# A change to a kernel

A Trainium2 kernel in raw Bass. Each change is traced through the code before it is run; then its result is given, and at the end why.

## The inputs

From the reference program:

~~~python
D_MODEL = 1024
BATCH = 1
SEQ = 1024
DEPTH = 2
GRID_W = 64
CTX_LEN = 256
HEAD_DIM = 64
ROPE_THETA = 10000.0
EPS = 1e-6
ATTN_SCALE = HEAD_DIM ** -0.5
Q_BLOCK = 128
ATT_WIDTH = D_MODEL // 2
ATT_HEADS = ATT_WIDTH // HEAD_DIM
ATT_KV_HEADS = ATT_HEADS // 4
ATT_GROUP = ATT_HEADS // ATT_KV_HEADS
ATT_KV_WIDTH = ATT_KV_HEADS * HEAD_DIM
POOL_WINDOWS = (2, 4, 8, 16)
POOL_WIDTH = D_MODEL // 4
POOL_GROUP_DIM = POOL_WIDTH // len(POOL_WINDOWS)
NA_WIDTH = D_MODEL // 4
NA_HEADS = NA_WIDTH // HEAD_DIM
NA_KH_MAX = 8
NA_KW = 16
MIX_WIDTH = ATT_WIDTH + POOL_WIDTH + NA_WIDTH
IN_SPLITS = (ATT_WIDTH, ATT_KV_WIDTH, ATT_KV_WIDTH, ATT_WIDTH,
             POOL_WIDTH, POOL_WIDTH,
             NA_WIDTH, NA_WIDTH, NA_WIDTH, NA_WIDTH)
IN_OFFSETS = tuple(int(o) for o in np.cumsum((0,) + IN_SPLITS))
IN_WIDTH = IN_OFFSETS[-1]
SPLIT_POINTS = IN_OFFSETS[1:-1]
DEPTH_2 = 1
CHUNK = 64
PLE_DIM = 256
FOX_HEADS = 8
FOX_HEAD_DIM = 64
RWKV_HEADS = 8
DECAY_LORA = 64
def setup_inputs(seed=0):
    out = dict(first_inputs(seed))
    for name, value in second_inputs(seed + 1).items():
        if name != "x":
            out[name + "_2"] = value
    return out
def setup_inputs(seed=0):
    import zlib
    import numpy as np
    out = dict(_drawn_inputs(seed))
    spreads = {}
    factors = {'att_q_gain': 8.0,
     'att_k_gain': 8.0,
     'pool_scale': 3.705,
     'na_q_gain': 8.0,
     'na_k_gain': 8.0,
     'na_rpb': 8.0,
     'k_k_2': 3.84,
     'gn_g_2': 4.255,
     'gn_b_2': 22.029,
     'g_ple_2': 200.0,
     'g_ffn_2': 3.304,
     'conv_b_2': 3.218,
     'p_2': 8.0,
     'w_ple_gate_2': 8.0,
     'w_ple_up_2': 8.0}
    for name, (base, spread) in spreads.items():
        noise = np.random.default_rng([zlib.crc32(name.encode()), seed]).standard_normal(out[name].shape)
        drawn = base * np.exp(spread * noise) if base else spread * noise
        out[name] = __import__('jax').numpy.asarray(drawn.astype(out[name].dtype))
    for name, factor in factors.items():
        out[name] = (out[name] * factor).astype(out[name].dtype)
    return out
~~~

## The kernel

This version passes the check below. Parts that the changes do not touch are left out, as marked.

~~~python
from contextlib import ExitStack
import concourse.bass as bass
import numpy as np
from concourse import mybir
ACT = mybir.ActivationFunctionType
ALU = mybir.AluOpType
AX_X = mybir.AxisListType.X
F32 = mybir.dt.float32
F32R = mybir.dt.float32r
P = 128
D = 1024
KD = D // P
SEQ = 1024
CTX = 256
TOK = SEQ + CTX
HD = 64
# ... lines 17 to 28 left out
CHUNK = 64
D_FF = 2816
FF_TILES = D_FF // P
FOX_TILES = 4
C_LOW = 32
R_TILES = 4
R_ALL = 3 * R_TILES + 2
R_HEADS = 2 * R_TILES
N_CHUNKS = SEQ // CHUNK
LEVELS = 6
GN_EPS = 64e-5
DECAY_RATE = float(np.exp(-0.5))
def constants():
# ... lines 42 to 67 left out
    i, tt = np.arange(P)[:, None] % CHUNK, np.arange(CHUNK)[None]
# ... lines 69 to 94 left out
class Counter:
    def __init__(self, eng, sem):
        self.eng, self.sem, self.n = eng, sem, 0
    def done(self, ins):
        self.n = self.n + 1
        ins.then_inc(self.sem, 1)
        self.eng.wait_ge(self.sem, self.n)
class Program:
    def __init__(self, nc, ins, out, stack):
        self.nc, self.ins, self.out, self.stack = nc, ins, out, stack
        self.acc = stack.enter_context(nc.psum_tensor("acc", [P, 2, 3 * BANK], F32))
        self.aux = stack.enter_context(nc.psum_tensor("aux", [P, 2, BANK], F32))
# ... lines 107 to 115 left out
    def pair(self, st, name, shape, side="left"):
        return (self.sbuf(st, name + "_hi", shape, F32R, side), self.sbuf(st, name + "_lo", shape, F32R, side))
    def sem(self, name):
        self.names += 1
        self.semaphores.append(self.nc.alloc_semaphore(f"{name}_{self.names}"))
        return self.semaphores[-1]
# ... lines 122 to 141 left out
    def __init__(self, pg, st, nk, ahead=None):
# ... lines 143 to 155 left out
    def __init__(self, pg, st, nk, tiles, raw=None, side="left", extra=()):
        self.pg, self.tiles, self.extra = pg, tiles, extra
# ... lines 158 to 211 left out
    for b, halves in ((0, (w.half_loaded, w.loaded[0])), (1, (w.loaded[1],))):
# ... lines 213 to 234 left out
def multiply(pg, pe, w, rhs, acc, chunks, nk, acc_ready, acc_free, n, turns=1, maker=None, beside=None):
# ... lines 236 to 297 left out
def gemm_store(pg, w_of, n, rhs, z, chunks, nk=KD, func=None, loads=()):
# ... lines 299 to 328 left out
def gemm_residual(pg, cn, w_of, n, rhs, x, parts, nk, store=None, squares=None, maker_in=None, beside_in=None, x_source=None, ahead=None, following=None, late=False):
# ... lines 330 to 459 left out
        self.pg, self.cn, self.x, self.h, self.gain, self.u, self.rstd_all = pg, cn, x, h, gain, u, rstd_all
# ... lines 461 to 473 left out
        nc, pg = self.pg.nc, self.pg
# ... lines 475 to 480 left out
        nc, pg = self.pg.nc, self.pg
# ... lines 482 to 507 left out
def part_tiles(pg, tiles, dst, loads=()):
# ... lines 509 to 530 left out
def head_norm(pg, cn, jobs, width, rope):
    nc, I = pg.nc, pg.ins
# ... lines 533 to 535 left out
    with ExitStack() as st:
# ... lines 537 to 544 left out
        rot_ready, rot_used, level_ready, done = pg.sem("rot_ready"), pg.sem("rot_used"), pg.sem("level_ready"), pg.sem("done")
        with nc.Block() as block:
# ... lines 547 to 589 left out
            def _(dve):
# ... lines 591 to 597 left out
                def turn(j):
                    z, gain = jobs[j]
                    dve.wait_ge(rot_ready, j + 1)
                    if j >= 1:
                        dve.wait_ge(done, j)
# ... lines 603 to 605 left out
                    nc.vector.tensor_tensor(z[:, 0:SEQ], level[:], turned[:], ALU.add).then_inc(done, 1)
# ... lines 607 to 613 left out
                if rope:
                    dve.wait_ge(done, n)
            if rope:
                @block.gpsimd
                def _(pool):
                    for j, (z, gain) in enumerate(jobs):
                        pool.wait_ge(normed, j + 1)
                        if j >= 1:
                            pool.wait_ge(done, j)
# ... lines 623 to 626 left out
def pair_attention(pg, cn, pairs, q_cols, totals, ring, first_idle, beside=None, mask=None, parts=None):
# ... lines 628 to 632 left out
    for p, pair in enumerate(pairs):
        first_exp.append(len(exps))
        for q0, qn, tiles in pair.blocks:
# ... lines 636 to 658 left out
    at = 2 * len(exps)
    for b in reversed(range(len(blocks))):
        first, last, p, q0, qn = blocks[b]
        at = min(at - 1, 2 * first - 3)
# ... lines 663 to 699 left out
    with ExitStack() as st:
# ... lines 701 to 724 left out
        halves = (slice(0, HD), slice(HD, P))
# ... lines 726 to 734 left out
        with nc.Block() as block:
# ... lines 736 to 827 left out
            def _(act):
                def prep(p, i):
                    pair, b, cols = pairs[p], p % 2, slice(0, pairs[p].q.shape[-1])
                    if i == 0 and p >= 2:
                        act.wait_ge(scored, first_exp[p - 1])
                    hh, rows = i // 2 % 2, halves[i // 2 % 2]
                    if p == 0 and i >= 2:
                        return
                    if i < 4:
                        dst = qs[rows, b, hh, cols] if i % 2 == 0 else q2[0:HD, b, hh, cols]
                        nc.scalar.copy(dst, pair.q[rows]).then_inc(q_rounded, 1)
                    else:
                        nc.scalar.copy(ks[halves[i % 2], b, hh, :], pair.k[rows]).then_inc(k_rounded, 1)
                def copy_row(b):
                    first, last, p, q0, qn = blocks[b]
                    act.wait_ge(row_made, b + 1)
                    nc.scalar.copy(q2[HD:HD + 1, p % 2, :, q0:q0 + qn], pg.aux[0:1, :, 0:qn]).then_inc(row_copied, 1)
# ... lines 845 to 875 left out
            def _(dve):
                def first_copies():
                    pair, cols, rows = pairs[0], slice(0, pairs[0].q.shape[-1]), halves[1]
                    for hh in range(2 if own_keys else 0):
                        for half in range(2):
                            nc.vector.tensor_copy(ks[halves[half], 0, hh, :], pair.k[halves[hh]]).then_inc(first_copied, 1)
                    nc.vector.tensor_copy(qs[rows, 0, 1, cols], pair.q[rows]).then_inc(first_copied, 1)
                    nc.vector.tensor_copy(q2[0:HD, 0, 1, cols], pair.q[rows]).then_inc(first_copied, 1)
                def part_pair(p, hh):
                    pair, b, cols, rows, other = pairs[p], p % 2, slice(0, pairs[p].q.shape[-1]), halves[hh], halves[1 - hh]
# ... lines 886 to 889 left out
                    nc.vector.tensor_tensor(qs[other, b, hh, cols], pair.q[rows], full(qs[rows, b, hh, cols]), ALU.subtract).then_inc(q_parted, 1)
                    if own_keys:
# ... lines 892 to 895 left out
                        nc.vector.tensor_tensor(k2[0:HD, b, hh, :], pair.k[rows], full(ks[rows, b, hh, :]), ALU.subtract).then_inc(k_parted, 1)
# ... lines 897 to 947 left out
            def _(pool):
                pool_rounded, pool_parted = pg.sem("pool_rounded"), pg.sem("pool_parted")
                n_parted = 0
                if own_keys:
                    pool.wait_ge(first_copied, 6)
                    nc.gpsimd.memset(full(k2[HD:HD + 1]), 1.0).then_inc(ones_made, 1)
                    pool.wait_ge(ones_made, 1)
                for e in sorted(pool_adds):
# ... lines 956 to 973 left out
                    for b in part_after.get(e, ()):
# ... lines 975 to 977 left out
                        nc.gpsimd.tensor_tensor(hi, out, pg.ones[:].to_broadcast([P, qn]), ALU.mult).then_inc(pool_rounded, 1)
# ... lines 979 to 982 left out
def attention_operands(pg, cn, l, mix, na, v_tok, k_twice, k_rest, table, inner, gates_in):
    nc, I = pg.nc, pg.ins
# ... lines 985 to 996 left out
    with ExitStack() as st:
# ... lines 998 to 1007 left out
        with nc.Block() as block:
# ... lines 1009 to 1062 left out
            def _(act):
                for i in range(2):
                    for half in range(2):
# ... lines 1066 to 1068 left out
                        nc.scalar.copy(k_twice[half * HD:(half + 1) * HD, i, :], k[i * HD:(i + 1) * HD]).then_inc(rounded, 1)
# ... lines 1070 to 1077 left out
            def _(dve):
                across = lambda m: m[:].unsqueeze(1).to_broadcast([P, NA_SLOTS, GRID_W])
                nc.vector.memset(full(k_rest[HD:HD + 1]), 1.0).then_inc(rest_cleared, 1)
# ... lines 1081 to 1100 left out
def neighbour_attention(pg, cn, units, v_of, pooling_in, ahead):
    nc = pg.nc
    n = len(units)
    rows = (slice(0, HD), slice(HD, P))
    groups, by_dve, by_act, before = [], [], [], [0]
    for i, (p, qb, pieces, bias, tiles) in enumerate(units):
# ... lines 1107 to 1113 left out
    with ExitStack() as st:
# ... lines 1115 to 1117 left out
        ctx_max, neg_max, sums, inv_sums = (pg.sbuf(st, k, [P, 2, 2]) for k in ("ctx_max", "neg_max", "sums", "inv_sums"))
# ... lines 1119 to 1132 left out
        with nc.Block() as block:
# ... lines 1134 to 1182 left out
            def _(dve):
                step = Counter(dve, own)
# ... lines 1185 to 1271 left out
class Modulation:
    def __init__(self, pg, cn, rows, l, mod, given, groups, slots, banks):
        self.pg, self.cn, self.rows, self.l, self.mod, self.groups, self.slots, self.banks = pg, cn, rows, l, mod, groups, slots, banks
# ... lines 1275 to 1284 left out
        tiles = self.pg.ins["w_mod"][self.l, first:first + 4].rearrange("t p k n -> p t k n")
# ... lines 1286 to 1296 left out
    def keep(self, act, i):
        act.wait_ge(self.acc_ready, i + 1)
        self.pg.nc.scalar.copy(self.rows[:, i, :], self.banks[i % 2][:, 0:P]).then_inc(self.copied, 1)
    def turn(self, pe, i):
        pe.wait_ge(self.copied, i + 1)
        self.pg.nc.tensor.transpose(self.banks[i % 2][:, P:2 * P], self.rows[:, i, :], self.cn["ident"][:]).then_inc(self.turned, 1)
# ... lines 1303 to 1308 left out
    def scales(self, dve, after):
        dve.wait_ge(self.added, after)
        step = Counter(dve, self.own)
# ... lines 1312 to 1315 left out
    nc, I = pg.nc, pg.ins
# ... lines 1317 to 1409 left out
class Pooling:
    def __init__(self, pg, st, l, z, out, parts):
        self.pg, self.l, self.z, self.out = pg, l, z, out
# ... lines 1413 to 1429 left out
    def sync(self, sp):
        I, l = self.pg.ins, self.l
# ... lines 1432 to 1434 left out
        for g in range(4):
            h = g % 2 * HD
            sp.dma_start(self.wts[h:h + HD, g // 2, h:h + HD], I["pool_w"][l, g]).then_inc(self.loaded, 16)
    def begin(self, pool):
        self.pg.nc.gpsimd.memset(self.wts[:], 0.0).then_inc(self.cleared, 1)
        self.step = Counter(pool, self.own)
    def advance(self, pool, first, last):
        g, z, step = self.pg.nc.gpsimd, self.z, self.step
        for kind, tile, i in self.plan[first:last]:
# ... lines 1444 to 1459 left out
            else:
# ... lines 1461 to 1465 left out
                else:
                    done = g.tensor_tensor(z[:, tile, s0:s0 + n], mid, z[:, tile, s0:s0 + n], ALU.subtract)
# ... lines 1468 to 1479 left out
def project(pg, cn, l, x, h, mix, na, pool_z, spare, square_parts, mod, gain_x, gain_c, gates_dram, weights, opened):
    nc, I = pg.nc, pg.ins
    last = l == DEPTH - 1
    narrow = MAIN if last else BOTH
    tiles = [(t, mix[:, t], narrow if t < 4 else BOTH) for t in range(6)]
# ... lines 1485 to 1506 left out
        at = s - n_first
# ... lines 1508 to 1528 left out
    with ExitStack() as st:
# ... lines 1530 to 1552 left out
        with nc.Block() as block:
            @block.sync
            def _(sp):
# ... lines 1556 to 1560 left out
                for i, g in enumerate(("att_q_gain", "att_k_gain", "na_q_gain", "na_k_gain")):
                    for half in range(2):
                        sp.dma_start(gains[half * HD:(half + 1) * HD, i:i + 1], I[g][l]).then_inc(small, 16)
# ... lines 1564 to 1735 left out
        self.pg, self.tiles, self.h, self.gates_dram, self.loads = pg, tiles, dst, gates_dram, loads
# ... lines 1737 to 1781 left out
def first_block(pg, cn, x_dram, arena, square_parts, after):
    nc, I = pg.nc, pg.ins
    gates_dram = nc.dram_tensor("mixer_gates", (P, KD, TOK), F32, kind="Internal").ap()
    with ExitStack() as both:
# ... lines 1786 to 1792 left out
        at = 14 * TOK
# ... lines 1794 to 1802 left out
        def next_in(st):
            rows = arena[:, 3 * TOK:3 * TOK + 6 * P].rearrange("p (g n) -> p g n", n=P)
# ... lines 1805 to 1849 left out
        pair_attention(pg, cn, [query_pair(p) for p in range(4)], SEQ + q_ctx * P, [by_head(5), total[:]], 4, 12 if last else 4, by_head(4))
# ... lines 1851 to 2038 left out
def forgetting_attention(pg, cn, q, k, v_tok, c_parts, minus_c, minus_row, causal, parts):
    n_tiles = SEQ // P
    with ExitStack() as st:
        total = pg.sbuf(st, "total", [P, 2, BANK])
        def forgetting_pair(p):
# ... lines 2044 to 2054 left out
            return Pair(q[:, p, :], maxima, blocks, lambda t, hh: v_tok[:, t, (2 * p + hh) * HD:(2 * p + hh + 1) * HD], k=k[:, p, :],
                        bias=lambda t, hh: minus_c[:, t, 2 * p + hh:2 * p + hh + 1])
        pair_attention(pg, cn, [forgetting_pair(p) for p in range(FOX_TILES)], SEQ,
                       [k[:, 0, :].rearrange("p (h n) -> p h n", h=2), total[:]], 3, 24, mask=causal[:, 1, :], parts=parts)
def branches(pg, cn, x, x_store, ahead, names, cols, ops, tail, end_decay, minus_c, drams):
    nc, I = pg.nc, pg.ins
    gates_dram, qk_dram, v_dram, c_dram, bonus_dram = drams
    H = 2 * FOX_TILES
# ... lines 2063 to 2120 left out
    with ExitStack() as st:
        hi, lo = pg.pair(st, "h", [P, KD, SEQ])
        raw_w = pg.sbuf(st, "weights", [P, 2, KD, P])
        pairs = [(ahead.hi, ahead.lo), pg.pair(st, "weights", [P, 2, KD, P])]
        w_hi, w_lo = pairs[1]
        ones = pg.ones[:].to_broadcast([P, KD * P]).rearrange("p (k n) -> p k n", n=P)
# ... lines 2127 to 2129 left out
        bonus, rstd_of = tail[:, 0:BANK], [tail[:, b * BANK:(b + 1) * BANK] for b in (1, 2)]
# ... lines 2131 to 2133 left out
        w_forget = tail[:, 3 * BANK:3 * BANK + KD * H].rearrange("p (k h) -> p k h", h=H)
        keep_mu, gains = (tail[:, 3 * BANK + at:3 * BANK + at + n_cols] for at, n_cols in ((KD * H, R_ALL), (KD * H + R_ALL, 2)))
        forget_bias = tail[0:H, 3 * BANK + KD * H + R_ALL + 2:3 * BANK + KD * H + R_ALL + 3]
        forget_hi, forget_lo = pg.pair(st, "w_forget", [P, KD, H])
# ... lines 2138 to 2170 left out
        small_loads += [(gains[half * HD:(half + 1) * HD, i:i + 1], I[g][0]) for half in range(2) for i, g in enumerate(("g_qnorm_2", "g_knorm_2"))]
        small_loads += [(w_forget, I["w_forget"]), (forget_bias, I["b_f_2"])]
        late_loads = [(low_up[half * HD:(half + 1) * HD, :], I[name][0]) for half, name in enumerate(("w_decay_up_2", "w_aaa_up_2"))]
        late_loads += [(running, I["c_running"][:, 0:BANK])]
        n_small = 16 * len(small_loads)
        with nc.Block() as block:
# ... lines 2177 to 2247 left out
            def _(pe):
                def norm():
# ... lines 2250 to 2263 left out
                    for c in range(2):
# ... lines 2265 to 2267 left out
                        if c == 0:
                            pe.wait_ge(x_inverted, 1)
                            for h in range(2):
                                for t in range(BANK // P):
                                    mm = nc.tensor.matmul(pg.aux[:, h, t * P:(t + 1) * P], pg.rstd[:, 4 * h + t:4 * h + t + 1].to_broadcast([P, P]),
                                                          cn["ident"][:], start=True, stop=True)
                                mm.then_inc(x_spread, 1)
                for kind, i in order:
# ... lines 2276 to 2301 left out
                    elif kind == "low":
# ... lines 2303 to 2309 left out
                        for b in range(2):
                            rows = slice(b * HD, (b + 1) * HD)
                            mm = nc.tensor.matmul(extra[b], low_up[rows, p * P:(p + 1) * P], part(3 * R_TILES, half)[rows], start=True, stop=True)
# ... lines 2313 to 2342 left out
            def _(act):
                step = Counter(act, act_step)
# ... lines 2345 to 2354 left out
                for kind, i in order:
# ... lines 2356 to 2388 left out
                    elif kind == "squash":
# ... lines 2390 to 2392 left out
                        if region == 3 * R_TILES:
                            nc.scalar.activation(part(region, c)[0:HD], part(region, c)[0:HD], ACT.Tanh).then_inc(squashed, 1)
# ... lines 2395 to 2411 left out
                    elif kind == "decay":
                        act.wait_ge(ksum_ready, i + 1)
                        nc.scalar.activation(sq, pg.aux[:, 0, :], ACT.Sqrt, scale=float(HD)).then_inc(krms_ready, 1)
# ... lines 2415 to 2421 left out
                    elif kind == "forget":
# ... lines 2423 to 2429 left out
                        step.n = 2
                        step.done(nc.scalar.activation(soft, logit, ACT.Abs))
                        step.done(nc.scalar.activation(soft, soft, ACT.Exp, scale=-1.0))
# ... lines 2433 to 2438 left out
            def _(dve):
                step = Counter(dve, own)
                tt, stt = nc.vector.tensor_tensor, nc.vector.scalar_tensor_tensor
                def keep(i):
# ... lines 2443 to 2458 left out
                    tt(dst, pg.acc[:, j % 2, c * BANK:(c + 1) * BANK], rstd_of[c], ALU.mult).then_inc(kept, 1)
                def norm():
# ... lines 2461 to 2471 left out
                    tt(forget_lo[:], w_forget, full(forget_hi[:]), ALU.subtract).then_inc(forget_parted, 1)
                for kind, i in order:
# ... lines 2474 to 2495 left out
                    elif kind == "rates":
# ... lines 2497 to 2503 left out
                        tt(sig, total, sig, ALU.subtract).then_inc(total_ready, 1)
                    elif kind == "decay":
# ... lines 2506 to 2509 left out
                        step.done(nc.vector.tensor_scalar(sq, sq, 1e-12, None, ALU.max))
                        step.done(nc.vector.reciprocal(sq, sq))
# ... lines 2512 to 2515 left out
                        step.done(nc.vector.tensor_scalar(total, rate, -1.0, col("k_a_2"), ALU.add, ALU.mult))
                        step.done(stt(k, total, 1.0, k, ALU.add, ALU.mult))
# ... lines 2518 to 2520 left out
                        nc.vector.tensor_copy(end_decay[:, p, half * 8:half * 8 + 8], cur[:, CHUNK - 1::CHUNK]).then_inc(a_done, 1)
# ... lines 2522 to 2527 left out
                    elif kind == "bonus":
                        p, half = divmod(i, 2)
                        dve.wait_ge(rksum_ready, i + 1)
                        stt(bonus, pg.aux[:, 1, :], float(HD), part(2 * R_TILES + p, half), ALU.mult, ALU.mult).then_inc(bonus_ready, 1)
                    elif kind == "forget":
                        dve.wait_ge(scaled, 4 * n_prep)
                        for c in range(2):
                            dve.wait_ge(logits_made, c + 1)
                            tt(logit[:, c * BANK:(c + 1) * BANK], extra[c][0:H], rstd_of[c][0:H], ALU.mult).then_inc(logit_scaled, 1)
                        dve.wait_ge(logs_ready, 1)
                        step.done(stt(logit, logit, 0.0, soft, ALU.min, ALU.subtract))
# ... lines 2539 to 2543 left out
def rwkv_scan(pg, cn, ops, end_decay, tail):
    nc, I = pg.nc, pg.ins
    H, n_tiles, pairs = R_HEADS, SEQ // P, R_TILES
    z, a_in, b_in = ops[:, 0:R_ALL], ops[:, R_ALL:R_ALL + R_TILES], ops[:, R_ALL + R_TILES:]
    BY_B, BY_K, TURN, FIRST, LAST = range(5)
    inner_steps = [BY_B, BY_K, TURN, FIRST]
# ... lines 2550 to 2553 left out
    at = {s: i for i, s in enumerate(inner_steps)}
    def evictions(s):
        if s in (BY_B, BY_K):
# ... lines 2557 to 2563 left out
    for t0 in range(0, n_tiles + 2, 2):
# ... lines 2565 to 2568 left out
        done, begun = 0, 0
        for s in inner_steps:
            for t in (t0, t0 + 1):
                order.append((t, s, None))
                begun += 1
                while done < len(outer_steps) and (done + 1) * 2 * Q <= begun * len(outer_steps):
                    order.append(outer_steps[done])
                    done += 1
    inner_at, used_after, evicted = {}, {}, [0, 0]
    for t, s, _ in order:
        if s is not None:
            inner_at[t, s] = len(inner_at)
            evicted = [a + b for a, b in zip(evicted, evictions(s))]
            used_after[t, s] = evicted
    pool_order = [(t, j) for t0 in range(0, n_tiles, 2) for j in range(LEVELS) for t in (t0, t0 + 1)]
    level_count = {step: i + 1 for i, step in enumerate(pool_order)}
    with ExitStack() as st:
        n_masks = (5 + LEVELS) * CHUNK
        masks = tail[:, 0:n_masks].rearrange("p (m n) -> p m n", n=CHUNK)
        eye, below = masks[:, 2, :], tail[:, (3 + LEVELS) * CHUNK:n_masks]
        by_b, by_k = (pg.sbuf(st, k, [P, 4, 2, H, CHUNK]) for k in ("by_b", "by_k"))
        levels_t = pg.sbuf(st, "level_t", [P, 2, 2, H, CHUNK])
        invs, turned = pg.sbuf(st, "inverse", [P, 2, pairs, 2, CHUNK]), pg.sbuf(st, "g_and_inverse_t", [P, 2, 2, H, CHUNK])
# ... lines 2592 to 2598 stand in the diff
        ps_u = pg.aux[:, :, pairs * CHUNK:2 * pairs * CHUNK]
        ps_y = [pg.acc[:, b, 2 * BANK:2 * BANK + pairs * CHUNK].rearrange("p (a n) -> p a n", n=CHUNK) for b in range(2)]
        loaded, made = pg.sem("masks_loaded"), pg.sem("inner_made")
        used_by_dve, used_by_act = pg.sem("used_by_dve"), pg.sem("used_by_act")
        level_t_ready = pg.sem("level_t_ready")
# ... lines 2604 to 2609 stand in the diff
            eng.wait_ge(used_by_dve, by_dve)
            if by_act:
                eng.wait_ge(used_by_act, by_act)
        with nc.Block() as block:
            @block.sync
            def _(sp):
                sp.dma_start(masks, I["c_scan"]).then_inc(loaded, 16)
            @block.tensor
            def _(pe):
                def by_feature(out, lhs, t):
                    for p in range(pairs):
                        for odd in range(2):
                            for ci in range(2):
                                tokens = slice(t * P + ci * CHUNK, t * P + (ci + 1) * CHUNK)
                                mm = nc.tensor.matmul(out[halves[ci], odd, :, p * CHUNK:(p + 1) * CHUNK], lhs[halves[odd], p, tokens],
                                                      ops[halves[odd], p:R_ALL + p + 1:R_ALL, tokens], start=True, stop=True)
                    return mm
                def turn(out, first, of):
                    for p in range(pairs):
                        c0 = first + p % 2 * P
                        mm = nc.tensor.transpose(out[:, p // 2 * BANK + c0:p // 2 * BANK + c0 + P], of(p), cn["ident"][:])
                    return mm
                def inner(t, s):
# ... lines 2633 to 2642 left out
                    elif s == BY_K:
# ... lines 2644 to 2649 left out
                    elif s == FIRST:
# ... lines 2651 to 2653 left out
                        for odd in range(2):
                            mm = nc.tensor.matmul(out[:, odd, 0], below, flat(level_t[:, 0, odd * pairs:(odd + 1) * pairs, :]), start=True, stop=True)
# ... lines 2656 to 2658 left out
                    elif s[0] == "n":
                        for p in range(pairs):
                            for odd in range(2):
                                for ci in range(2):
                                    mm = nc.tensor.matmul(out[halves[ci], odd, 0, p * CHUNK:(p + 1) * CHUNK], inv_t[halves[odd], 2 * p + ci, :],
                                                          g_sb[halves[odd], ci * pairs + p, :], start=True, stop=True)
                    else:
                        j = s[1]
                        turn(dst, 2 * P, both_heads)
                        pe.wait_ge(level_t_ready, level_count[t, j])
                        for p in range(pairs):
                            for ci in range(2):
                                for odd in range(2):
                                    mm = nc.tensor.matmul(out[halves[odd], ci, 0, p * CHUNK:(p + 1) * CHUNK], level_t[halves[ci], j % 2, odd * pairs + p, :],
                                                          inv[halves[ci], p, odd, :], start=True, stop=True)
                    mm.then_inc(made, 1)
                def outer(t, ci, s):
                    n, b, rows = 2 * t + ci, t % 4, halves[ci]
                    pair = lambda ap, p: ap[:, p, n * CHUNK:(n + 1) * CHUNK]
                    both = [(p, odd) for p in range(pairs) for odd in range(2)]
                    column = lambda p, odd: slice((2 * p + odd) * HD, (2 * p + odd + 1) * HD)
# ... lines 2680 to 2711 stand in the diff
                        pe.wait_ge(sum_begun, n + 1)
                        wait_used(pe, t, LAST)
                        for p, odd in both:
                            mm = nc.tensor.matmul(ps_u[rows, odd, p * CHUNK:(p + 1) * CHUNK], whole_t[halves[odd], b, p, ci, :],
                                                  x_sb[halves[odd], p, :], start=False, stop=True, skip_group_check=True)
                        mm.then_inc(u_ready, 1)
                    else:
                        pe.wait_ge(u_copied, n + 1)
                        wait_used(pe, t, BY_B)
                        for p, odd in both:
                            mm = nc.tensor.matmul(ps_s[halves[odd], p, :], tok[rows, b, 0, column(p, odd)], u_sb[rows, odd * pairs + p, :],
                                                  start=False, stop=True, skip_group_check=True)
                        mm.then_inc(sum_ready, 1)
                        for p, odd in both:
                            mm = nc.tensor.matmul(ps_y[n % 2][halves[odd], p, :], u_sb[rows, odd * pairs + p, :], by_b[rows, b, 0, odd * pairs + p, :],
                                                  start=False, stop=True, skip_group_check=True)
                        mm.then_inc(y_ready, 1)
                for t, s_in, s_out in order:
                    if s_in is not None:
                        inner(t, s_in)
# ... lines 2732 to 2734 left out
            def _(dve):
                step = Counter(dve, own)
                tt = nc.vector.tensor_tensor
                nc.vector.memset(state, 0.0).then_inc(state_ready, 1)
                dve.wait_ge(loaded, 16)
                last_column = invs[:].rearrange("p c a b n -> p (c a b) n")[:, :, CHUNK - 1:]
                step.done(nc.vector.tensor_copy(last_column, eye[:, CHUNK - 1:].unsqueeze(1).to_broadcast([P, 4 * pairs, 1])))
                def inner(t, s):
                    c, b = t % 2, t % 4
                    out = half_banks[c]
                    by_head = out[:, :, 0].rearrange("p b (a n) -> p b a n", n=CHUNK)
# ... lines 2746 to 2749 left out
                    if s in (BY_B, BY_K):
                        if t >= 4 and s == BY_B:
                            dve.wait_ge(y_ready, 2 * (t - 3))
                        dst = (by_b, by_k)[s == BY_K]
                        for odd in range(2):
                            tt(dst[:, b, :, odd * pairs:(odd + 1) * pairs, :], out[:, odd].rearrange("p w (a n) -> p w a n", n=CHUNK),
                               masks[:, 0:2].unsqueeze(2).to_broadcast([P, 2, pairs, CHUNK]), ALU.mult).then_inc(used_by_dve, 1)
                    elif s == FIRST:
                        tt(inv[:, :, :, 0:CHUNK - 1], eye[:, 0:CHUNK - 1].unsqueeze(1).unsqueeze(1).to_broadcast([P, 2, pairs, CHUNK - 1]),
                           by_head[:, :, :, 1:], ALU.add).then_inc(used_by_dve, 1)
                    elif s == LAST:
                        nc.vector.tensor_copy(flat(whole_t[:, b, 2:4].rearrange("p a b n -> p (a b) n")), out[:, 1, 0]).then_inc(used_by_dve, 1)
                        nc.vector.tensor_copy(tok[:, b, 2, 2 * P:], out[:, 1, 1]).then_inc(used_by_dve, 1)
                    elif s[0] == "n":
                        tt(inv, inv, by_head, ALU.add).then_inc(used_by_dve, 1)
                    else:
                        nc.vector.tensor_copy(turned[:, c, :, pairs:, :].rearrange("p w h n -> p w (h n)"), out[:, 1]).then_inc(used_by_dve, 1)
                def outer(t, ci, s):
                    n = 2 * t + ci
                    if s == 3:
# ... lines 2770 to 2779 stand in the diff
                    else:
                        inner(t, s_in)
            @block.scalar
            def _(act):
                def inner(t, s):
                    c, b = t % 2, t % 4
                    out = half_banks[c]
                    if evictions(s)[1] == 0:
                        return
                    act.wait_ge(made, inner_at[t, s] + 1)
                    if s == TURN:
                        if t >= 4:
                            act.wait_ge(y_ready, 2 * (t - 3))
                        for i in range(2):
                            nc.scalar.copy(tok[:, b, i, :], region[c][:, i * BANK:(i + 1) * BANK]).then_inc(used_by_act, 1)
                    elif s == LAST:
                        nc.scalar.copy(flat(whole_t[:, b, 0:2].rearrange("p a b n -> p (a b) n")), out[:, 0, 0]).then_inc(used_by_act, 1)
                        nc.scalar.copy(tok[:, b, 2, 0:2 * P], out[:, 0, 1]).then_inc(used_by_act, 1)
                    else:
                        nc.scalar.copy(turned[:, c, :, 0:pairs, :].rearrange("p w h n -> p w (h n)"), out[:, 0]).then_inc(used_by_act, 1)
                def outer(t, ci, s):
                    n, rows = 2 * t + ci, halves[ci]
                    if s == 0:
                        act.wait_ge(x_ready, n + 1)
                        nc.scalar.copy(x_sb[:], ps_x).then_inc(x_copied, 1)
                    elif s == 2:
                        act.wait_ge(u_ready, n + 1)
                        nc.scalar.copy(u_sb[rows].rearrange("p (b a) n -> p b (a n)", b=2), ps_u[rows]).then_inc(u_copied, 1)
                    elif s == 3:
                        act.wait_ge(y_ready, n + 1)
                        nc.scalar.copy(a_in[:, :, n * CHUNK:(n + 1) * CHUNK], ps_y[n % 2]).then_inc(y_copied, 1)
# ... lines 2811 to 2815 left out
                act.wait_ge(y_copied, N_CHUNKS)
            @block.gpsimd
            def _(pool):
                pool.wait_ge(loaded, 16)
                for t, j in pool_order:
# ... lines 2821 to 2825 left out
                    nc.gpsimd.tensor_tensor(levels_t[:, t % 2, j % 2], by_b[:, t % 4, 1], masks[:, 3 + j, :].unsqueeze(1).to_broadcast([P, H, CHUNK]),
                                            ALU.mult).then_inc(level_t_ready, 1)
def rwkv_finish(pg, cn, z, cols, y, bonus_dram, parts, loads, minus_row, causal, c_parts):
    nc, I = pg.nc, pg.ins
    hi, lo = parts
    per_tile = SEQ // P
    with ExitStack() as st:
        w = pg.sbuf(st, "w_gate_up", [P, R_TILES * P])
        sq, rows, masks = z[:, 0:2], z[:, 2], z[:, 3, 0:2 * P].rearrange("p (a n) -> p a n", n=P)
# ... lines 2835 to 2837 left out
        loads = loads + [(rows, I["c_minus_row"]), (masks, I["c_causal"])]
# ... lines 2839 to 2842 left out
        scaled, with_bonus, done = pg.sem("scaled"), pg.sem("with_bonus"), pg.sem("tile_done")
# ... lines 2844 to 2846 left out
        with nc.Block() as block:
# ... lines 2848 to 2856 left out
            def _(pool):
# ... lines 2858 to 2863 left out
                nc.gpsimd.tensor_copy(minus_row[:], rows).then_inc(rounded, 1)
# ... lines 2865 to 2867 left out
            def _(pe):
# ... lines 2869 to 2880 left out
                def gate(p):
                    if p >= 1:
                        pe.wait_ge(done, p)
# ... lines 2884 to 2887 left out
                def spread_rstd(p):
                    if p >= 2:
                        pe.wait_ge(scaled, p - 1)
                    for t in range(per_tile):
                        for hh in range(2):
                            one = rstd[:, p * per_tile + t, hh:hh + 1].to_broadcast([P, HD])
                            mm = nc.tensor.matmul(pg.acc[hh * HD:(hh + 1) * HD, p % 2, t * P:(t + 1) * P], one, cn["ident"][:], start=True, stop=True)
# ... lines 2895 to 2910 left out
            def _(act):
# ... lines 2912 to 2919 left out
                for p in range(R_TILES):
                    act.wait_ge(done, p + 1)
                    nc.scalar.copy(hi[:, p, :], bonus[:, p, :]).then_inc(y_rounded, 1)
            @block.vector
            def _(dve):
                tt, stt = nc.vector.tensor_tensor, nc.vector.scalar_tensor_tensor
                nc.vector.memset(eps[:], GN_EPS).then_inc(eps_made, 1)
                def low(p):
                    dve.wait_ge(y_rounded, p + 1)
                    tt(lo[:, p, :], bonus[:, p, :], full(hi[:, p, :]), ALU.subtract).then_inc(y_parted, 1)
                for p in range(R_TILES):
                    dve.wait_ge(mean_ready, p + 1)
                    tt(y[:, p, :], y[:, p, :], pg.acc[:, p % 2, 0:SEQ], ALU.subtract).then_inc(centred, 1)
                dve.wait_ge(rounded, 2)
                tt(c_parts[C_LOW:C_LOW + 2 * FOX_TILES], c_sum, full(c_parts[0:2 * FOX_TILES]), ALU.subtract).then_inc(c_parted, 1)
# ... lines 2935 to 2938 left out
                for p in range(R_TILES):
# ... lines 2940 to 2946 left out
                    tt(bonus[:, p, :], bonus[:, p, :], flat(pg.aux[:]), ALU.mult).then_inc(done, 1)
# ... lines 2948 to 2954 left out
SEVEN = len(LEFT)
HALF = KD // 2
class SevenWeights:
    def __init__(self, pg, hi, lo, sums, raws, first_made, n_clear):
        self.pg, self.hi, self.lo, self.sums, self.raws, self.first_made, self.n_clear = pg, hi, lo, sums, raws, first_made, n_clear
# ... lines 2960 to 2975 left out
    def add(self, pool, i):
        tt = self.pg.nc.gpsimd.tensor_tensor
# ... lines 2978 to 2983 left out
        tt(s1, a21, a22, ALU.add).then_inc(self.summed, 1)
        pool.wait_ge(self.summed, 4 * i + 1)
        tt(s2, s1, a11, ALU.subtract).then_inc(self.summed, 1)
        tt(s3, a11, a21, ALU.subtract).then_inc(self.summed, 1)
        pool.wait_ge(self.summed, 4 * i + 2)
        tt(s4, a12, s2, ALU.subtract).then_inc(self.summed, 1)
# ... lines 2990 to 3002 left out
class SevenNorm:
    def __init__(self, pg, cn, x, operands, gain, kept_sum, first_made):
        self.pg, self.cn, self.x, self.gain, self.kept_sum, self.first_made = pg, cn, x, gain, kept_sum, first_made
# ... lines 3006 to 3009 left out
        self.sums = [RIGHT.index(name) for name in ("T2", "T1", "T3", "T4")]
        self.added_as = {"T1": 1, "T2": 2, "T3": 3, "T4": 4}
    def halves(self, part, k):
# ... lines 3013 to 3019 left out
    def tensor(self, pe):
        nc, pg = self.pg.nc, self.pg
        for c in range(2):
            for t in range(BANK // P):
                mm = nc.tensor.matmul(pg.aux[:, c, t * P:(t + 1) * P], pg.rstd[:, 4 * c + t:4 * c + t + 1].to_broadcast([P, P]),
# ... lines 3025 to 3031 left out
    def scalar(self, act):
        for k in range(KD):
            act.wait_ge(self.scaled, k + 1)
            self.pg.nc.scalar.copy(self.halves(self.hi, k), self.tile(k)).then_inc(self.rounded, 1)
# ... lines 3036 to 3041 left out
    def gpsimd(self, pool):
        for k in range(1, KD, 2):
            pool.wait_ge(self.rounded, k + 1)
            self.pg.nc.gpsimd.tensor_tensor(self.halves(self.lo, k), self.tile(k), full(self.halves(self.hi, k)), ALU.subtract).then_inc(self.odd_parted, 1)
    def vector(self, dve):
        nc, pg = self.pg.nc, self.pg
        dve.wait_ge(self.spread, 2)
        for k in range(KD):
            tile = self.x[:, k, :]
            nc.vector.scalar_tensor_tensor(tile, tile, self.gain(k), flat(pg.aux[:]), ALU.mult, ALU.mult).then_inc(self.scaled, 1)
            if k % 2:
                dve.wait_ge(self.rounded, k)
                nc.vector.tensor_tensor(self.halves(self.lo, k - 1), self.tile(k - 1), full(self.halves(self.hi, k - 1)), ALU.subtract).then_inc(self.even_parted, 1)
# ... lines 3055 to 3058 left out
    def sums_by_vector(self, dve):
        tt = self.pg.nc.vector.tensor_tensor
# ... lines 3061 to 3064 left out
        tt(t1, b12, b11, ALU.subtract).then_inc(self.added, 1)
        dve.wait_ge(self.added, 1)
        tt(t2, b22, t1, ALU.subtract).then_inc(self.added, 1)
        tt(t3, b22, b12, ALU.subtract).then_inc(self.added, 1)
        dve.wait_ge(self.added, 3)
        dve.wait_ge(self.odd_parted, HALF // 2)
        tt(self.kept_sum, b21, t2, ALU.subtract).then_inc(self.added, 1)
# ... lines 3072 to 3074 left out
class SevenSums:
    def __init__(self, pg, made, banks, held):
        self.pg, self.made, self.banks = pg, made, banks
# ... lines 3078 to 3089 left out
    def step(self, dve, i, o, dst):
        tt = self.pg.nc.vector.tensor_tensor
        done = (SEVEN - 1) * i + o - 1
        dve.wait_ge(self.made, SEVEN * i + o + 1)
        bank = self.banks[o]
        if o == 1:
            dve.wait_ge(self.first_kept, i + 1)
            op = tt(self.level, self.first, bank, ALU.add)
        elif o == 2:
            op = tt(dst[0], self.first, bank, ALU.add)
        elif o == 3:
            dve.wait_ge(self.bank_free, (SEVEN - 1) * i + 1)
            op = tt(self.other, self.level, bank, ALU.add)
        elif o == 4:
            dve.wait_ge(self.bank_free, done)
            tt(dst[3], self.other, bank, ALU.add)
            op = tt(self.level, self.level, bank, ALU.add)
        elif o == 5:
            op = tt(dst[1], self.other, bank, ALU.add)
        else:
            dve.wait_ge(self.bank_free, (SEVEN - 1) * i + 4)
            op = tt(dst[2], self.level, bank, ALU.add)
        op.then_inc(self.bank_free, 1)
def feed_forward(pg, cn, x, x_dram, g_dram, gain):
    nc, I = pg.nc, pg.ins
# ... lines 3115 to 3117 left out
    n_up, tail = FF_TILES, parts[-1][0]
    n_pairs = n_up - 1
    final = n_pairs - 1
    with ExitStack() as st:
# ... lines 3122 to 3124 left out
        operands = (operand_hi, operand_lo)
# ... lines 3126 to 3128 left out
        sums = pg.sbuf(st, "weight_sums", [P, 4, HALF, P])
        raw_w = pg.sbuf(st, "weights", [P, 2, KD, P])
        held = pg.sbuf(st, "held", [P, 3, BANK])
        more = [pg.sbuf(st, "more", [P, SEQ]) for _ in range(2)]
# ... lines 3133 to 3148 left out
        ones = pg.ones[:].to_broadcast([P, KD * P]).rearrange("p (k n) -> p k n", n=P)
# ... lines 3150 to 3170 left out
        with nc.Block() as block:
# ... lines 3172 to 3371 left out
            def _(dve):
# ... lines 3373 to 3398 left out
                for i in range(n_pairs):
                    for o in range(1, SEVEN):
                        post.step(dve, i, o, dst)
# ... lines 3402 to 3407 left out
                for q, (p0, n, t) in enumerate(jobs):
# ... lines 3409 to 3414 left out
                    if p0 == tail and t >= 2:
# ... lines 3416 to 3420 left out
def second_block(pg, cn, x_dram, names, cols, minus_c, end_decay, arena, hold, started):
    nc, I = pg.nc, pg.ins
# ... lines 3423 to 3425 left out
    pg.c_dram = dram("forget_sums_spill", (2 * FOX_TILES, SEQ))
    with ExitStack() as st:
        gain = lambda name: (lambda k: cols[name][:, k:k + 1])
        with ExitStack() as join:
            with ExitStack() as mix:
                with ExitStack() as attended:
                    ops = arena[:, 0:(R_ALL + 2 * R_TILES) * SEQ].rearrange("p (t n) -> p t n", n=SEQ)
                    x = arena[:, KD * TOK:2 * KD * TOK].rearrange("p (t n) -> p t n", n=TOK)[:, :, 0:SEQ]
                    branches(pg, cn, x, x_dram, started[0], names, cols, ops, arena[:, (R_ALL + 2 * R_TILES) * SEQ:], end_decay, minus_c, (gates_dram, qk_dram, v_dram, pg.c_dram, bonus_dram))
                    pg.end_section()
                    started[1].close()
                    z, a_in = ops[:, 0:R_ALL], ops[:, R_ALL:R_ALL + R_TILES]
                    rwkv_scan(pg, cn, ops, end_decay, arena[:, (R_ALL + 2 * R_TILES) * SEQ:])
                    y_rwkv = pg.pair(mix, "y_rwkv", [P, R_TILES, SEQ], side="right")
# ... lines 3440 to 3471 left out
def build(nc, ins, out):
    with ExitStack() as stack:
        pg = Program(nc, ins, out, stack)
        cn = {"ident": pg.sbuf(stack, "ident", [P, P])}
        cn["mean"] = pg.sbuf(stack, "mean", [P, 1])
        pg.dense = pg.sbuf(stack, "dense", [P, P])
        cn["eps"] = pg.sbuf(stack, "eps", [P, 1])
        pg.ones = pg.sbuf(stack, "ones", [P, 1])
# ... lines 3480 to 3485 left out
        minus_c, end_decay = pg.sbuf(stack, "minus_c", [P, SEQ // P, 2 * FOX_TILES]), pg.sbuf(stack, "end_decay", [P, R_TILES, N_CHUNKS])
        pg.rstd = pg.sbuf(stack, "rstd_by_token", [P, TOK // P])
# ... lines 3488 to 3513 left out
        after = lambda raw: Ahead(pg, begun, KD, weight_tiles(ins["w_fox"], 2 * FOX_TILES * P), raw, "right", [(cols["g_mix_2"][:], ins["g_mix_2"])])
# ... lines 3515 to 3551 left out
def kernel(**inputs):
# ... lines 3553 to 3565 left out
    ins = {name: nc.dram_tensor(f"in_{name}", a.shape, mybir.dt.from_np(a.dtype), kind="ExternalInput").ap()
# ... lines 3567 to 3571 left out
~~~

## The check

Each version is built for the chip and then run in the instruction-level simulator with its race detector on. The run must end, and the outputs must be finite and agree with the reference within bounds. A version can fail by a data race, a semaphore race, a deadlock, NaN or inf, wrong values, a read of memory that it has not written, or a refusal by the build. The simulator fills memory that was never written with NaN and refuses most reads of bytes that still belong to an earlier tile.

## Change 1, to the kernel above

~~~diff
--- before.py
+++ after.py
@@ -2592,7 +2592,7 @@
         whole_t = pg.sbuf(st, "whole_inverse_t", [P, 4, pairs, 2, CHUNK])
         tok = pg.sbuf(st, "token_major", [P, 4, 3, R_TILES * P])
         x_sb = pg.sbuf(st, "x", [P, pairs, CHUNK])
-        u_sb, state = (tail[:, n_masks + c:n_masks + c + 512].rearrange("p (h n) -> p h n", n=n) for c, n in ((0, CHUNK), (512, P)))
+        u_sb, state = (tail[:, n_masks + c:n_masks + c + w].rearrange("p (h n) -> p h n", n=CHUNK) for c, w in ((0, 512), (512, pairs * HD)))
         region = [pg.acc[:, b, 0:2 * BANK] for b in range(2)]
         half_banks = [r.rearrange("p (b w n) -> p b w n", b=2, w=2) for r in region]
         ps_x, ps_s = (pg.aux[:, b, 0:pairs * CHUNK].rearrange("p (a n) -> p a n", n=CHUNK) for b in range(2))
@@ -2604,6 +2604,7 @@
         x_ready, x_copied, u_ready, u_copied = pg.sem("x_ready"), pg.sem("x_copied"), pg.sem("u_ready"), pg.sem("u_copied")
         sum_ready, state_ready, y_ready, y_copied = pg.sem("sum_ready"), pg.sem("state_ready"), pg.sem("y_ready"), pg.sem("y_copied")
         sum_begun, own = pg.sem("sum_begun"), pg.sem("dve_step")
+        x_begun, y_begun = pg.sem("x_begun"), pg.sem("y_begun")
         halves = (slice(0, CHUNK), slice(CHUNK, P))
         def wait_used(eng, t, s):
             by_dve, by_act = used_after[t, s]
@@ -2680,32 +2681,36 @@
                     if t >= n_tiles - 2 and s != 1 and (n, s) > (2 * (n_tiles - 2), 2):
                         keep_busy(pg, region[0], 3)
                     if s == 0:
-                        pe.wait_ge(state_ready, n + 1)
                         wait_used(pe, t, BY_K)
                         wait_used(pe, t, LAST)
                         if n >= 1:
                             pe.wait_ge(x_copied, n)
                             pe.wait_ge(u_copied, n)
                         for p, odd in both:
-                            nc.tensor.matmul(ps_x[halves[odd], p, :], pair(a_in, p), state[:, p, odd * HD:(odd + 1) * HD],
-                                             start=(p == 0), stop=False, skip_group_check=True)
+                            mm = nc.tensor.matmul(ps_x[halves[odd], p, :], by_k[rows, b, 1, odd * pairs + p, :], tok[rows, b, 2, column(p, odd)],
+                                                  start=(p == 0), stop=False, skip_group_check=True)
+                        mm.then_inc(x_begun, 1)
+                        if n >= 2:
+                            pe.wait_ge(y_copied, n - 1)
                         for p, odd in both:
-                            mm = nc.tensor.matmul(ps_x[halves[odd], p, :], by_k[rows, b, 1, odd * pairs + p, :], tok[rows, b, 2, column(p, odd)],
+                            mm = nc.tensor.matmul(ps_y[n % 2][halves[odd], p, :], tok[rows, b, 2, column(p, odd)], by_k[rows, b, 0, odd * pairs + p, :],
+                                                  start=(p == 0), stop=False, skip_group_check=True)
+                        mm.then_inc(y_begun, 1)
+                        pe.wait_ge(x_begun, n + 1)
+                        pe.wait_ge(state_ready, n + 1)
+                        for p, odd in both:
+                            mm = nc.tensor.matmul(ps_x[halves[odd], p, :], pair(a_in, p)[halves[odd]], state[halves[odd], p, :],
                                                   start=False, stop=True, skip_group_check=True)
                         mm.then_inc(x_ready, 1)
                     elif s == 1:
-                        wait_used(pe, t, BY_K)
                         wait_used(pe, t, TURN)
                         for p, odd in both:
                             mm = nc.tensor.matmul(ps_s[halves[odd], p, :], tok[rows, b, 1, column(p, odd)], tok[rows, b, 2, column(p, odd)],
                                                   start=(p == 0), stop=False, skip_group_check=True)
                         mm.then_inc(sum_begun, 1)
-                        if n >= 2:
-                            pe.wait_ge(y_copied, n - 1)
-                        for p in range(pairs):
-                            nc.tensor.matmul(ps_y[n % 2][:, p, :], state[:, p, :], pair(z, p), start=(p == 0), stop=False, skip_group_check=True)
+                        pe.wait_ge(y_begun, n + 1)
                         for p, odd in both:
-                            nc.tensor.matmul(ps_y[n % 2][halves[odd], p, :], tok[rows, b, 2, column(p, odd)], by_k[rows, b, 0, odd * pairs + p, :],
+                            nc.tensor.matmul(ps_y[n % 2][halves[odd], p, :], state[halves[odd], p, :], pair(z, p)[halves[odd]],
                                              start=False, stop=False, skip_group_check=True)
                     elif s == 2:
                         pe.wait_ge(x_copied, n + 1)
@@ -2770,10 +2775,8 @@
                         dve.wait_ge(sum_ready, n + 1)
                         if n >= 1:
                             dve.wait_ge(state_ready, n + 1)
-                        for odd in range(2):
-                            block = state[halves[odd], :, odd * HD:(odd + 1) * HD]
-                            step.done(tt(block, block, ps_s[halves[odd]], ALU.add))
-                        tt(state, state, end_decay[:, :, n:n + 1].to_broadcast([P, R_TILES, P]), ALU.mult).then_inc(state_ready, 1)
+                        step.done(tt(state, state, ps_s, ALU.add))
+                        tt(state, state, end_decay[:, :, n:n + 1].to_broadcast([P, R_TILES, HD]), ALU.mult).then_inc(state_ready, 1)
                 for t, s_in, s_out in order:
                     if s_in is None:
                         outer(t, *s_out)
~~~

### Trace

1. Hunks in order.
   - Hunk 1: `state` becomes `[P, 4, 64]` (256 columns of `tail`) instead of `[P, 4, 128]`; `u_sb` keeps 512 columns as `[P, 8, 64]`.
   - Hunk 2: adds semaphores `x_begun` and `y_begun`.
   - Hunk 3: in PE outer step 0, the `by_k` matmuls into `ps_x` go first, then the `by_k`/`tok` matmuls into `ps_y` (moved from step 1). The waits on `x_begun` and `state_ready` follow, then the state matmuls with K=64. In step 1 the `BY_K` wait goes, `y_copied` moves to step 0, and the state part of `ps_y` becomes eight half-row matmuls after `y_begun`.
   - Hunk 4: DVE adds `ps_s` to all of `state` in one op, and the decay broadcast is `HD` wide.

2. Layout. `pairs` is `R_TILES` = 4, so `w` is 512 and then 4*64 = 256. `state` spans `n_masks+512` to `n_masks+768`, inside the old span that ended at `n_masks+1024`. Its writer before the first read is `nc.vector.memset(state, 0.0).then_inc(state_ready, 1)`, and PE waits for `state_ready` >= 1 at n=0. All 256 columns are covered, so no unwritten byte is read.

3. Does the arithmetic agree? Before, head (p, odd) lived in rows `halves[odd]`, columns `odd*HD:(odd+1)*HD`, and the off-diagonal blocks stayed zero. They were set to zero, never added to, and only multiplied.
   - For `ps_x`, the new lhsT is `pair(a_in, p)[halves[odd]]`, 64 features by 64 tokens, and the rhs is 64 by 64. The output is tokens by values at `ps_x[halves[odd], p, :]`, which is the old sum without zero terms.
   - For `ps_y`, `state[halves[odd], p, :].T @ z[halves[odd]]` gives values by tokens at `halves[odd]`. The old block-diagonal product put the same numbers there.
   - Operand pairs share start partitions 0 or 64, as a matmul's row tile needs.

4. DVE shapes. `ps_s` is `aux[:, 1, 0:256]` viewed as `[P, 4, 64]`, equal to `state`. There is one PSUM input, the output is SBUF, and everything is fp32, so the op is legal. `end_decay[:, :, n:n+1]` broadcasts to `[P, 4, 64]`. `step.done` puts a wait on the add before the multiply reads it. Its counter now rises once instead of twice per chunk, and `Counter` tracks its own number, so no constant goes stale in the printed lines.

5. PSUM bits. At n=0, (0,0) with start clears quadrants 0 and 1 of aux bank 0; (0,1) clears quadrants 2 and 3; then p=1..3 overwrite on clear bits. The state matmuls have `start=False` and find bits set, so they add. `ps_y[n % 2]` follows the same sequence in its own bank, `acc[:, b, 2*BANK...]`. The later state and `u_sb` matmuls add. Can the `ps_x` start harm `ps_u`, which uses columns 256:512 of both aux banks? Its preceding chunk is already copied: `pe.wait_ge(u_copied, n)`. `ps_u` of chunk n comes in step 2, after both clears (`ps_x` start for bank 0, `ps_s` start for bank 1). The bits it relies on are clear.

6. Early writes beside other engines. At n=1, step 0 now writes aux bank 0 before `state_ready` >= 2, while DVE may still read `ps_s` in aux bank 1. The banks are different. ACT's reads of aux bank 0 for chunk 0 are finished, by `x_copied` >= 1 and `u_copied` >= 1. The `ps_y[1]` write can overlap ACT reading `ps_y[0]`, again another bank. At n=2, `ps_y[0]` is rewritten after `y_copied` >= 1, which is chunk 0's copy; at n=15 the wait is 14, which covers chunk 13, the same bank.

7. Row tiles. With ci=1 the `by_k` matmuls use rows 64-127 and write partitions 0-63 too. The state matmul with odd=0 uses rows 0-63 into the same quadrants and bank. The Trainium skill's PSUM page says different row tiles of one tiling mode writing one bank and quadrant collide unless synchronized. `mm.then_inc(x_begun, 1)` sits on the last `by_k` matmul, matmuls complete in order, and `pe.wait_ge(x_begun, n + 1)` precedes the state matmuls. The same holds for `ps_y` through `y_begun`, waited on in step 1.

8. Inside the state group, odd=0 is row tile 0 into quadrants 0-1 and odd=1 is row tile 64 into quadrants 2-3 of the same bank, with no wait. The measured collision is per bank and quadrant, so these are disjoint. The vendor sentence quoted there speaks of a whole bank, and printed groups such as `out[halves[ci], odd, ...]` place row tiles in separate banks. This is a residual doubt, though the stated measurement favours safety.

9. Later transitions between row tiles.
   - Step 1 state into `ps_y`, then step 3 `u_sb[rows]` into `ps_y`: step 3 waits for `u_copied` n+1. That follows `u_ready`, issued after the step 1 matmuls, so they are complete.
   - `ps_x` state, then `ps_u` in bank 0: step 2 waits `x_copied` n+1.
   - `ps_s` from step 3 of n-1, then step 1 of n with the other `rows`: step 0 still waits for `state_ready` n+1 between them, which follows `sum_ready`.
   - First `ps_x` of chunk n after `ps_u` of n-1: `u_copied` >= n.

10. Are the moved reads ready? Step 0's `by_k[rows, b, 0]` comes from the same DVE ops as index 1, covered by `wait_used(pe, t, BY_K)`. `tok[rows, b, 2]` is covered by `wait_used(pe, t, LAST)`, both engines counted. The removed step 1 wait repeated step 0's. Slot reuse at t+4 is held by `y_ready` >= 2*(t-3) in DVE and ACT, later than all these reads.

11. State overwrite. PE reads `state` in steps 0 and 1 of chunk n. DVE adds only after `sum_ready` n+1, put on a step 3 matmul that completes after both.

12. Could the earlier `y_copied` wait deadlock? Step 0 of n=2 needs ACT's step 3 of n=0, which needs `y_ready` 1 from PE's step 3 of n=0, issued two chunks before. PE already waits there for ACT's `u_copied` of n=1. ACT's dispatch loop is left out, so its exact placement is not visible, but the printed `outer` puts the copy at step 3 in the shared order. The waits on `x_begun` and `y_begun` follow increments already issued by the same queue, once per chunk and with one incrementer each.

13. Weighing. Layout, accumulation bits, slot reuse and semaphore counts all close. The riskiest new access is the row-tiled state matmul into `ps_x` over quadrants just written from the other row tile, closed by `pe.wait_ge(x_begun, n + 1)`. The remaining doubt is a whole-bank reading of the row-tile rule in step 8, which would show as a data race. The forecast is a pass.

Verdict before the run: it passes the check (chance of passing: 84 in 100).

### Result

The version passed the check. It also gave the right result on a Trainium2 chip.

## Why change 1 passed

A near version failed with a data race:

~~~text
PsumBankConflict: PSUM bank conflict (core 0): PE WRITE(aux) and the earlier PE WRITE(aux) both use PSUM bank 6, partitions 64-95, and nothing orders them: the earlier instruction is PE instruction #10020 and engine PE is only synchronized with PE instructions through #9980. PSUM collision: two Tensor Engine matmuls from different row tiles (stationary operands at SBUF partitions 0 and 64, tiling mode 64x64) write the same PSUM bank quadrant (partitions 64-127 and 64-127) without ordering. The PE array runs different row tiles of one tiling mode concurrently; on trn2 this is NRT error 1004 (PSUM_COLLISION) at 4 or more fp32 columns per matmul and silently wrong sums at 1-2 columns.
[cut]
~~~

From that version to this one:

~~~diff
--- before.py
+++ after.py
@@ -2605,4 +2605,5 @@
         sum_ready, state_ready, y_ready, y_copied = pg.sem("sum_ready"), pg.sem("state_ready"), pg.sem("y_ready"), pg.sem("y_copied")
         sum_begun, own = pg.sem("sum_begun"), pg.sem("dve_step")
+        x_begun, y_begun = pg.sem("x_begun"), pg.sem("y_begun")
         halves = (slice(0, CHUNK), slice(CHUNK, P))
         def wait_used(eng, t, s):
@@ -2687,11 +2688,14 @@
                             pe.wait_ge(u_copied, n)
                         for p, odd in both:
-                            nc.tensor.matmul(ps_x[halves[odd], p, :], by_k[rows, b, 1, odd * pairs + p, :], tok[rows, b, 2, column(p, odd)],
-                                             start=(p == 0), stop=False, skip_group_check=True)
+                            mm = nc.tensor.matmul(ps_x[halves[odd], p, :], by_k[rows, b, 1, odd * pairs + p, :], tok[rows, b, 2, column(p, odd)],
+                                                  start=(p == 0), stop=False, skip_group_check=True)
+                        mm.then_inc(x_begun, 1)
                         if n >= 2:
                             pe.wait_ge(y_copied, n - 1)
                         for p, odd in both:
-                            nc.tensor.matmul(ps_y[n % 2][halves[odd], p, :], tok[rows, b, 2, column(p, odd)], by_k[rows, b, 0, odd * pairs + p, :],
-                                             start=(p == 0), stop=False, skip_group_check=True)
+                            mm = nc.tensor.matmul(ps_y[n % 2][halves[odd], p, :], tok[rows, b, 2, column(p, odd)], by_k[rows, b, 0, odd * pairs + p, :],
+                                                  start=(p == 0), stop=False, skip_group_check=True)
+                        mm.then_inc(y_begun, 1)
+                        pe.wait_ge(x_begun, n + 1)
                         pe.wait_ge(state_ready, n + 1)
                         for p, odd in both:
@@ -2705,4 +2709,5 @@
                                                   start=(p == 0), stop=False, skip_group_check=True)
                         mm.then_inc(sum_begun, 1)
+                        pe.wait_ge(y_begun, n + 1)
                         for p, odd in both:
                             nc.tensor.matmul(ps_y[n % 2][halves[odd], p, :], state[halves[odd], p, :], pair(z, p)[halves[odd]],
~~~

The new state matmuls into `ps_x` have K=64 and take row tile `halves[odd]`. The `by_k` matmuls before them take `halves[ci]` and write the same bank quadrants. Where ci and odd differ, two row tiles meet. The rule comes from the message and the Trainium skill's PSUM page: different row tiles of one tiling mode writing one bank quadrant need ordering, and queue order is not enough. `mm.then_inc(x_begun, 1)` on the last `by_k` matmul, then `pe.wait_ge(x_begun, n + 1)`, supplies it.

The near version lacked both. `acc` fills banks 0-5, so bank 6 is the first bank of `aux`. Stationary operands at partitions 0 and 64, both writing 64-127, likely are the ci=0, odd=1 `by_k` matmul and the odd=1 state matmul. The instruction #10020 lay beyond PE's synchronized point #9980. `pe.wait_ge(state_ready, n + 1)` could not cover it: that signal comes from the memset of `state` at n=0 and later depends on the previous chunk's `sum_ready`, in either case before these writes.

`y_begun` closes the same pattern for `ps_y`; the message does not name that pair. In the kernel before the change, the state matmuls spanned all 128 rows, so they were not a 64-row tile beside another.

The trace in hindsight. The forecast was right. Step 7 decided it: it found the changed row tile in the same quadrants and the two self-waits that order it. It used ci=1, odd=0, the mirror of the likely reported pair. Step 8's open doubt, two row tiles of one bank in disjoint quadrants, is settled for the checker by the pass; the right chip result is consistent with it. The page's clean runs on different quadrants of one bank paired two different engines, so they do not measure two TensorE row tiles. Step 12 rested partly on ACT's left-out dispatch loop; the completed run settles that no deadlock arises there.

To carry over. When a full-row accumulating matmul is split into 64-row tiles, compare each one's row tile with that of earlier matmuls writing the same PSUM bank quadrants, and look for a completion wait between them even on the one TensorE queue.
